# A change to a kernel

A Trainium2 kernel in Tile. Each change is traced through the code before it is run; then its result is given, and at the end why.

## The inputs

From the reference program:

~~~python
D_MODEL = 2048
BATCH = 1
SEQ = 256
DEPTH = 2
N_MEM = 256
GRID_W = 64
HEAD_DIM = 128
MIX_WIDTH = D_MODEL
MEM_HEADS = 4
MEM_WIDTH = MEM_HEADS * HEAD_DIM
TOK_WIDTH = MIX_WIDTH - MEM_WIDTH
CHUNK = 128
A_GROUPS = TOK_WIDTH // HEAD_DIM
A_GROUP_DIM = HEAD_DIM
Q_HEADS = TOK_WIDTH // HEAD_DIM
KV_HEADS = 4
Q_PER_KV = Q_HEADS // KV_HEADS
KV_WIDTH = KV_HEADS * HEAD_DIM
Q_BLOCK = 128
ROPE_THETA = 10000.0
ROPE_PAIRS = HEAD_DIM // 4
D_FF = ((8 * D_MODEL // 3 + 255) // 256) * 256
N_MIXERS = 2
N_A = (DEPTH + 1) // 2
N_B = DEPTH // 2
EPS = 1e-6
kernel_name = "hybrid_gmlp_axial_gqa_memory_encoder"
_drawn_inputs = setup_inputs
def setup_inputs(seed: int = 0) -> dict:
    key = jax.random.key(seed)
    ks = jax.random.split(key, 20)
    f32 = jnp.float32
    def nrm(k, shape, fan_in):
        return jax.random.normal(k, shape, f32) * (fan_in ** -0.5)
    def gain(k, shape):
        return 1.0 + 0.02 * jax.random.normal(k, shape, f32)
    return {
        "x": jax.random.normal(ks[0], (BATCH, SEQ, D_MODEL), f32),
        "mem": jax.random.normal(ks[1], (BATCH, N_MEM, D_MODEL), f32),
        "g_mix": gain(ks[2], (DEPTH, D_MODEL)),
        "g_ffn": gain(ks[3], (DEPTH, D_MODEL)),
        "w_in_a": nrm(ks[4], (N_A, D_MODEL, 2 * TOK_WIDTH + MEM_WIDTH), D_MODEL),
        "g_v_a": gain(ks[5], (N_A, TOK_WIDTH)),
        "w_spatial": nrm(ks[6], (N_A, A_GROUPS, CHUNK, CHUNK), CHUNK),
        "b_spatial": 0.02 * jax.random.normal(ks[7], (N_A, A_GROUPS, CHUNK), f32),
        "w_in_b": nrm(ks[8], (N_B, D_MODEL, TOK_WIDTH + 2 * KV_WIDTH + MEM_WIDTH), D_MODEL),
        "g_q_b": gain(ks[9], (N_B, HEAD_DIM)),
        "g_k_b": gain(ks[10], (N_B, HEAD_DIM)),
        "g_mem": gain(ks[11], (DEPTH, D_MODEL)),
        "w_mem_kv": nrm(ks[12], (DEPTH, D_MODEL, 2 * MEM_WIDTH), D_MODEL),
        "g_mq": gain(ks[13], (DEPTH, HEAD_DIM)),
        "g_mk": gain(ks[14], (DEPTH, HEAD_DIM)),
        "w_out": nrm(ks[15], (DEPTH, MIX_WIDTH, D_MODEL), MIX_WIDTH),
        "w_gate_up": nrm(ks[16], (DEPTH, D_MODEL, 2 * D_FF), D_MODEL),
        "w_down": nrm(ks[17], (DEPTH, D_FF, D_MODEL), D_FF),
    }
def setup_inputs(seed=0):
    import zlib
    import numpy as np
    out = dict(_drawn_inputs(seed))
    spreads = {}
    factors = {'g_mix': 3.162,
     'g_ffn': 3.025,
     'g_v_a': 4.681,
     'b_spatial': 4.845,
     'g_q_b': 8.0,
     'g_k_b': 8.0,
     'g_mem': 8.0,
     'g_mq': 8.0,
     'g_mk': 8.0}
    for name, (base, spread) in spreads.items():
        noise = np.random.default_rng([zlib.crc32(name.encode()), seed]).standard_normal(out[name].shape)
        drawn = base * np.exp(spread * noise) if base else spread * noise
        out[name] = __import__('jax').numpy.asarray(drawn.astype(out[name].dtype))
    for name, factor in factors.items():
        out[name] = (out[name] * factor).astype(out[name].dtype)
    return out
~~~

## The kernel

This version passes the check below.

~~~python
from contextlib import ExitStack
import numpy as np
import concourse.bass as bass
import concourse.tile as tile
from concourse import mybir
from concourse.masks import make_identity
from concourse._compat import with_exitstack
F32 = mybir.dt.float32
F32R = mybir.dt.float32r
AF = mybir.ActivationFunctionType
ALU = mybir.AluOpType
AX = mybir.AxisListType
P = 128
D = 2048
S = 256
DEPTH = 2
HD = 128
TOK = 1536
MEMW = 512
DFF = 5632
GRID_W = 64
ROPE_THETA = 10000.0
EPS = 1e-6
NB = 512
NT = S // P
KD = D // P
KC2 = 2
KC4 = 4
MIX_TILES = 36
FFN_TILES = 26
W_TILES = 3
class Parts:
    def __init__(self):
        self.ap, self.whole = {}, {}
    def put(self, kc, t, hi, lo):
        self.ap[kc, t] = (hi, lo)
    def get(self, kc, t):
        return self.ap[kc, t]
@with_exitstack
def encoder(ctx: ExitStack, tc: tile.TileContext, x, mem, g_mix, g_ffn, w_in_a, g_v_a, w_spatial, b_spatial,
            w_in_b, g_q_b, g_k_b, g_mem, w_mem_kv, g_mq, g_mk, w_out, w_gate_up, w_down, rope_c, rope_s, out):
    nc = tc.nc
    PS = bass.MemoryType.PSUM
    const = ctx.enter_context(tc.tile_pool(name="const", bufs=1))
    xp = ctx.enter_context(tc.tile_pool(name="xp", bufs=1))
    hp = ctx.enter_context(tc.tile_pool(name="hp", bufs=16))
    wp = ctx.enter_context(tc.tile_pool(name="wp", bufs=W_TILES))
    kp = ctx.enter_context(tc.tile_pool(name="kp", bufs=2))
    sp = ctx.enter_context(tc.tile_pool(name="sp", bufs=4))
    dram = ctx.enter_context(tc.tile_pool(name="dram", bufs=1, space=bass.MemoryType.DRAM))
    psa = ctx.enter_context(tc.tile_pool(name="psa", bufs=4, space=PS))
    psm = ctx.enter_context(tc.tile_pool(name="psm", bufs=4, space=PS))
    room = {}
    uid = [0]
    def nm(s):
        uid[0] += 1
        return f"{s}_{uid[0]}"
    def big(dt=F32, shape=None):
        return room["p"].tile(shape or [P, NB], dt, tag="a", name=nm("a"))
    def small(n, long=False):
        return sp.tile([P, n], F32, tag=f"{'r' if long else 's'}{n}", name=nm(f"s{n}"), bufs=8 if long else 6)
    def misc():
        return psm.tile([P, NB], F32, tag="m", name=nm("m"))
    def v4(a):
        return a.rearrange("p (c n) -> p c n", n=P)
    def bcast4(col):
        return col.unsqueeze(2).to_broadcast([P, 4, P])
    junk = kp.tile([P, NB], F32, name="junk", bufs=1)
    clock = [0]
    queue = []
    def later(delay, fn):
        queue.append((clock[0] + delay, len(queue), fn))
    def tick():
        clock[0] += 1
        run_due(clock[0])
    def run_due(until):
        while True:
            due = sorted(q for q in queue if q is not None and q[0] <= until)
            if not due:
                return
            queue[due[0][1]] = None
            due[0][2]()
    def flush():
        run_due(1 << 30)
    ident = const.tile([P, P], F32, name="ident")
    make_identity(nc, ident)
    mhalf = const.tile([P, 8], F32, name="mhalf")
    nc.gpsimd.memset(mhalf, -0.5)
    X = [[xp.tile([P, NB], F32, name=f"x_{t}_{j}") for j in range(4)] for t in range(NT)]
    def load_x(t, j):
        nc.sync.dma_start(X[t][j], x[0, t * P:(t + 1) * P, j * NB:(j + 1) * NB])
    gst, gcol = {}, {}
    def load_gain(kind, g):
        gst[kind] = const.tile([32, P], F32, name=f"gst_{kind}")
        nc.scalar.dma_start(gst[kind], g.rearrange("l (c p) -> (l c) p", p=P))
    def gain_columns(kind):
        gcol[kind] = const.tile([P, 32], F32, name=f"gcol_{kind}")
        gps = misc()
        nc.tensor.transpose(gps[:, :32], gst[kind], ident[:32, :32])
        nc.vector.tensor_copy(gcol[kind], gps[:, :32])
    def gslice(kind, l):
        return gcol[kind][:, 16 * l:16 * l + 16]
    load_gain("mix", g_mix)
    nc.scalar.activation(junk[:, :8], mhalf, AF.Square)
    load_x(0, 0)
    gain_columns("mix")
    bst = const.tile([12, P], F32, name="bst")
    bcol = const.tile([P, 12], F32, name="bcol")
    ghead, rope_t = {}, {}
    def load_tables(l):
        names = [(f"mq{l}", g_mq[l], True), (f"mk{l}", g_mk[l], False)]
        if l:
            names += [("q", g_q_b[0], True), ("k", g_k_b[0], False)]
            r = big()
            for i, (key, src) in enumerate((("c", rope_c), ("s", rope_s))):
                rope_t[key] = v4(r)[:, NT * i:NT * i + NT]
                nc.gpsimd.dma_start(rope_t[key], src.rearrange("(t p) d -> p t d", p=P))
        t = big()
        for i, (key, src, query) in enumerate(names):
            ghead[key] = t[:, i * P:(i + 1) * P]
            nc.gpsimd.dma_start(ghead[key], src.partition_broadcast(P))
            if query:
                nc.gpsimd.tensor_scalar(ghead[key], ghead[key], HD ** -0.5, 0.0, ALU.mult, ALU.add)
    def load_rest_of_constants():
        load_gain("mem", g_mem)
        load_gain("ffn", g_ffn)
        nc.scalar.dma_start(bst, b_spatial[0])
    def columns():
        gain_columns("mem")
        gain_columns("ffn")
        bps = misc()
        nc.tensor.transpose(bps[:, :12], bst, ident[:12, :12])
        nc.vector.tensor_copy(bcol, bps[:, :12])
    def rsqrt_mean(ss, n, width, r=None):
        m = small(n)
        nc.gpsimd.tensor_scalar(m, ss, 1.0 / width, EPS, ALU.mult, ALU.add)
        if r is None:
            r = small(n, long=True)
        nc.gpsimd.tensor_tensor(r, m, mhalf[:, :n], ALU.pow)
        return r
    def split(src, shape):
        hi = big(F32R, shape)
        lo = big(F32R, shape)
        nc.scalar.copy(hi, src)
        nc.vector.tensor_tensor(lo, src, hi.bitcast(F32), ALU.subtract)
        return hi, lo
    def matmul3(out, a, b, start, stop):
        nc.tensor.matmul(out, lhsT=a[0], rhs=b[0], start=start, stop=False)
        nc.tensor.matmul(out, lhsT=a[1], rhs=b[0], start=False, stop=False)
        nc.tensor.matmul(out, lhsT=a[0], rhs=b[1], start=False, stop=stop)
    def transpose4(src, dst):
        for c in range(4):
            nc.tensor.transpose(dst[:, c * P:(c + 1) * P], src[:, c * P:(c + 1) * P], ident)
    def square_sum(src, out):
        nc.scalar.activation(junk, src, AF.Square, accum_out=out)
    def norm_piece(src, t, j, g, parts, keep):
        tp = misc()
        transpose4(src, tp)
        gained(tp, t, j, g, parts, keep)
        return tp
    def kept(dt, shape):
        return hp.tile(shape, dt, tag="h", name=nm("h"))
    def gained(tp, t, j, g, parts, keep):
        hi = keep(F32R, [P, 4, P])
        lo = keep(F32R, [P, 4, P])
        for c in range(4):
            gc = g[:, 4 * j + c:4 * j + c + 1]
            nc.scalar.activation(hi[:, c, :], v4(tp)[:, c, :], AF.Copy, scale=gc)
            nc.vector.scalar_tensor_tensor(lo[:, c, :], v4(tp)[:, c, :], gc, hi[:, c, :].bitcast(F32), ALU.mult,
                                           ALU.subtract)
            parts.put(4 * j + c, t, hi[:, c, :], lo[:, c, :])
        parts.whole[j, t] = hi, lo
    class Norm:
        def __init__(self):
            self.ss = [small(4, long=True) for _ in range(NT)]
        def add(self, src, t, j):
            square_sum(src, self.ss[t][:, j:j + 1])
        def finish(self, out=(None, None)):
            self.r = []
            for t in range(NT):
                tot = small(1)
                nc.vector.tensor_reduce(tot, self.ss[t], AX.X, ALU.add)
                self.r.append(rsqrt_mean(tot, 1, D, out[t]))
    def halves(raw, n, step=KC4):
        hi = wp.tile([P, KC4, NB], F32R, tag="whi", name=nm("whi"))[:, :n]
        lo = wp.tile([P, KC4, NB], F32R, tag="wlo", name=nm("wlo"))[:, :n]
        for c in range(0, n, step):
            cut = slice(c, min(c + step, n))
            nc.scalar.copy(hi[:, cut], raw[:, cut])
            nc.vector.tensor_tensor(lo[:, cut], raw[:, cut], hi[:, cut].bitcast(F32), ALU.subtract)
        return [(hi[:, c, :], lo[:, c, :]) for c in range(n)]
    class Linear:
        def __init__(self, parts, w, n0, nk=KD):
            self.parts, self.w, self.n0, self.left, self.first, self.raw = parts, w, n0, nk, True, {}
            self.acc = [psa.tile([P, NB], F32, tag="acc", name=nm("acc")) for _ in range(NT)]
        def fetch(self, k0, n):
            raw = wp.tile([P, KC4, NB], F32, tag="raw", name=nm("raw"), bufs=3)
            src = self.w[k0 * P:(k0 + n) * P, self.n0:self.n0 + NB]
            nc.sync.dma_start(raw[:, :n], src.rearrange("(c p) n -> p c n", p=P))
            self.raw[k0] = raw
        def run(self, units):
            for k0, n in units:
                if k0 not in self.raw:
                    self.fetch(k0, n)
                raw = self.raw.pop(k0)
                parts = halves(raw[:, :n], n, KC2)
                for s in range(0, n, KC2):
                    m = min(KC2, n - s)
                    self.left -= m
                    for t in range(NT):
                        for c in range(m):
                            matmul3(self.acc[t], self.parts.get(k0 + s + c, t), parts[s + c],
                                    self.first and c == 0, self.left == 0 and c == m - 1)
                    self.first = False
                    tick()
            return self.acc
    kd = [(k, KC4) for k in range(0, KD, KC4)]
    def linear(parts, w, n0, units=kd, nk=KD):
        return Linear(parts, w, n0, nk).run(units)
    def activation_sums(a0, a1):
        q = big(F32, [P, 4, P])
        nc.vector.tensor_tensor(q[:, 0], a1[:, 0], a1[:, 1], ALU.subtract)
        nc.vector.tensor_tensor(q[:, 2], a1[:, 0], a0[:, 0], ALU.subtract)
        nc.vector.tensor_tensor(q[:, 1], a0[:, 0], q[:, 0], ALU.subtract)
        nc.vector.tensor_tensor(q[:, 3], a0[:, 1], q[:, 1], ALU.subtract)
        hi, lo = split(q, [P, 4, P])
        return [(hi[:, i, :], lo[:, i, :]) for i in range(4)]
    class Pair:
        def __init__(self, parts, sums, w, na, nb, order, fast, into=None):
            self.parts, self.sums, self.w, self.na, self.nb, self.into = parts, sums, w, na, nb, into
            self.bank, self.part, self.ready = {}, {}, {}
            self.order, self.fast = order, fast
            some = [i for i in order if i in fast]
            many = len(order) - len(some)
            self.of = {1: len(some), 5: len(some), 6: len(some), 7: len(some), 8: 2 * many}
            self.most = len(some) + 2 * many
            self.inmost = some[-1] if some else None
            self.out = into
        def run(self, follow=None):
            for n, i in enumerate(self.order):
                self.prepare(i)
                if n + 1 < len(self.order):
                    self.prepare(self.order[n + 1])
                elif follow:
                    follow.prepare(follow.order[0])
                (self.seven if i in self.fast else self.eight)(i, *self.ready.pop(i))
                if i == self.inmost:
                    self.inner()
        def prepare(self, i):
            if i in self.ready:
                return
            raw = self.fetch(i)
            self.ready[i] = (raw,)
            if i in self.fast:
                T = room["p"].tile([P, KC4, NB], F32, tag="T", name=nm("T"), bufs=2)
                nc.vector.tensor_tensor(T[:, 0:2], raw[:, 1:4:2], raw[:, 0:1].to_broadcast([P, 2, NB]), ALU.add)
                nc.vector.tensor_tensor(T[:, 2], T[:, 0], raw[:, 3], ALU.add)
                nc.vector.tensor_tensor(T[:, 3], T[:, 2], raw[:, 2], ALU.add)
                self.ready[i] = raw, T
        def fetch(self, i):
            raw = wp.tile([P, KC4, NB], F32, tag="raw", name=nm("raw"), bufs=3)
            rows = slice(2 * i * P, (2 * i + 2) * P)
            for cut, n0 in ((slice(1, 3), self.na), (slice(0, 4, 3), self.nb)):
                nc.sync.dma_start(raw[:, cut], self.w[rows, n0:n0 + NB].rearrange("(c p) n -> p c n", p=P))
            return raw
        def add(self, name, a, b):
            if name not in self.bank:
                self.bank[name] = misc() if name in (1, 5, 6, 7) else psa.tile([P, NB], F32, tag="acc", name=nm("acc"))
                self.part[name] = 0
            self.part[name] += 1
            matmul3(self.bank[name], a, b, self.part[name] == 1, self.part[name] == self.of.get(name, self.most))
        def seven(self, i, raw, T):
            W = halves(raw[:, 1:4], 3)
            V = halves(T, 4)
            get, (q5, s2, q7, q3) = self.parts.get, self.sums[i]
            k0, k1 = 2 * i, 2 * i + 1
            inner = [(1, get(k0, 0), W[0]), (5, q5, V[0]), (7, q7, V[1]), (6, s2, V[2])]
            outer = [(2, get(k1, 0), W[1]), (3, q3, W[2]), (4, get(k1, 1), V[3])]
            if self.bank:
                inner, outer = inner[:1] + outer[:2], inner[1:] + outer[2:]
            for some in (inner, outer):
                for name, a, b in some:
                    self.add(name, a, b)
                tick()
        def eight(self, i, raw):
            done = i == self.order[-1]
            w01, w00, w10, w11 = halves(raw, 4)
            get, k0, k1 = self.parts.get, 2 * i, 2 * i + 1
            for t, names in ((0, (2, 3)), (1, (4, 8))):
                for name, pair in zip(names, ((w00, w10), (w01, w11))):
                    self.add(name, get(k0, t), pair[0])
                    self.add(name, get(k1, t), pair[1])
                if done:
                    self.outer(t)
                tick()
        def inner(self):
            b, o = self.bank, self.into
            e, v, f, y = [room["p"].tile([P, NB], F32, tag=f"e{i}", name=nm("e"), bufs=1) for i in range(4)]
            nc.scalar.copy(e, b[1])
            nc.vector.tensor_tensor(v, b[6], e, ALU.subtract)
            nc.vector.tensor_tensor(f, b[5], v, ALU.add)
            nc.vector.tensor_tensor(v, b[7], v, ALU.add)
            nc.vector.tensor_tensor(y, b[7], f, ALU.add)
            if o:
                for (t, n), x, op in (((0, 0), e, ALU.add), ((0, 1), f, ALU.add), ((1, 0), v, ALU.subtract),
                                      ((1, 1), y, ALU.add)):
                    later(1 + 2 * t + n, lambda o=o[t][n], x=x, op=op: nc.vector.tensor_tensor(o, o, x, op))
            self.out = o or [[e, f], [v, y]]
        def outer(self, t):
            o = self.out
            for n, name in enumerate(((2, 3), (4, 8))[t]):
                op = ALU.subtract if name == 4 and not self.into else ALU.add
                nc.vector.tensor_tensor(o[t][n], self.bank[name], o[t][n], op)
    def head_norm(acc, r, gain, rope=False):
        ss = small(8)
        for t in range(NT):
            for h in range(4):
                hs = slice(h * P, (h + 1) * P)
                nc.scalar.activation(junk[:, hs], acc[t][:, hs], AF.Square, scale=r[t],
                                     accum_out=ss[:, 4 * t + h:4 * t + h + 1])
        rh = rsqrt_mean(ss, 8, HD)
        res = []
        for t in range(NT):
            rr = small(4)
            nc.vector.tensor_scalar(rr, rh[:, 4 * t:4 * t + 4], r[t], None, ALU.mult)
            qn = big()
            for h in range(4):
                hs = slice(h * P, (h + 1) * P)
                nc.vector.scalar_tensor_tensor(qn[:, hs], acc[t][:, hs], rr[:, h:h + 1], gain, ALU.mult, ALU.mult)
            if rope:
                q5 = qn.rearrange("p (n a h e) -> p n a h e", a=2, h=2, e=32)
                t1 = big()
                nc.vector.tensor_tensor(v4(t1), v4(qn), rope_t["c"][:, t, :].unsqueeze(1).to_broadcast([P, 4, P]), ALU.mult)
                t2 = big()
                t25 = t2.rearrange("p (n a h e) -> p n a h e", a=2, h=2, e=32)
                rs4 = rope_t["s"][:, t, :].rearrange("p (a h e) -> p a h e", h=2, e=32)
                for h in range(2):
                    nc.vector.tensor_tensor(t25[:, :, :, h, :], q5[:, :, :, 1 - h, :],
                                            rs4[:, :, h, :].unsqueeze(1).to_broadcast([P, 4, 2, 32]), ALU.mult)
                nc.vector.tensor_tensor(t1, t1, t2, ALU.add)
                qn = t1
            res.append(qn)
        return res
    def heads_T(qn):
        hi = [big(F32R, [P, 2, S]) for _ in range(2)]
        lo = [big(F32R, [P, 2, S]) for _ in range(2)]
        for t in range(NT):
            ts = slice(t * P, (t + 1) * P)
            tp = misc()
            transpose4(qn[t], tp)
            for pr in range(2):
                src = v4(tp)[:, 2 * pr:2 * pr + 2, :]
                nc.scalar.copy(hi[pr][:, :, ts], src)
                nc.vector.tensor_tensor(lo[pr][:, :, ts], src, hi[pr][:, :, ts].bitcast(F32), ALU.subtract)
        return hi, lo
    def attend(qn, waits, keys, values, kv_of, kc0, parts):
        st = {}
        def head(p, h):
            return p[0][h // 2][:, h % 2, :], p[1][h // 2][:, h % 2, :]
        def queries():
            st["qT"] = heads_T(qn)
        def scores(pr):
            for h in (2 * pr, 2 * pr + 1):
                kp_ = head(keys(), kv_of(h))
                qp_ = head(st["qT"], h)
                sc = misc()
                for t in range(NT):
                    ts = slice(t * P, (t + 1) * P)
                    matmul3(sc[:, t * S:(t + 1) * S], (qp_[0][:, ts], qp_[1][:, ts]), kp_, True, True)
                nmx = small(2)
                nc.vector.tensor_reduce(nmx, sc.rearrange("p (t k) -> p t k", t=NT), AX.X, ALU.max, negate=True)
                pe = big()
                sm = small(2)
                for t in range(NT):
                    nc.scalar.activation(pe[:, t * S:(t + 1) * S], sc[:, t * S:(t + 1) * S], AF.Exp,
                                         bias=nmx[:, t:t + 1], accum_out=sm[:, t:t + 1])
                rcp = small(2)
                nc.vector.reciprocal(rcp, sm)
                for t in range(NT):
                    nc.vector.tensor_scalar(pe[:, t * S:(t + 1) * S], pe[:, t * S:(t + 1) * S], rcp[:, t:t + 1], None,
                                            ALU.mult)
                st["p", h] = pe
        def turn(pr):
            for h in (2 * pr, 2 * pr + 1):
                pn = st["p", h]
                pt = misc()
                for t in range(NT):
                    for kc in range(2):
                        nc.tensor.transpose(pt[:, kc * S + t * P:kc * S + (t + 1) * P],
                                            pn[:, t * S + kc * P:t * S + (kc + 1) * P], ident)
                st["t", h] = split(pt, [P, NB])
        def weigh(pr):
            V = values()
            po = misc()
            for hh in range(2):
                h = 2 * pr + hh
                kv = kv_of(h)
                phi, plo = st["t", h]
                for kc in range(2):
                    vhi, vlo = V[kc]
                    vs, ks = slice(kv * P, (kv + 1) * P), slice(kc * S, (kc + 1) * S)
                    matmul3(po[:, hh * S:(hh + 1) * S], (vhi[:, vs], vlo[:, vs]), (phi[:, ks], plo[:, ks]),
                            kc == 0, kc == 1)
            hi, lo = split(po.rearrange("p (h s) -> p h s", h=2), [P, 2, S])
            for hh in range(2):
                for t in range(NT):
                    ts = slice(t * P, (t + 1) * P)
                    parts.put(kc0 + 2 * pr + hh, t, hi[:, hh, ts], lo[:, hh, ts])
        later(waits[0], queries)
        for wait, f in zip(waits[1:], (scores, turn, weigh)):
            for pr in range(2):
                later(wait + pr, lambda f=f, pr=pr: f(pr))
    def scaled(acc, r):
        res = []
        for t in range(NT):
            hi = big(F32R)
            lo = big(F32R)
            nc.scalar.activation(hi, acc[t], AF.Copy, scale=r[t])
            nc.vector.scalar_tensor_tensor(lo, acc[t], r[t], hi.bitcast(F32), ALU.mult, ALU.subtract)
            res.append((hi, lo))
        return res
    memT = [[dram.tile([P, NB], F32, name=f"memT_{t}_{j}") for j in range(4)] for t in range(NT)]
    mem_r = [const.tile([P, 1], F32, name=f"mem_r{t}") for t in range(NT)]
    class Memory:
        def __init__(self, l):
            self.l, self.parts, self.r = l, Parts(), mem_r
            if l == 0:
                self.norm = Norm()
        def prep(self, delay, apart):
            def load(j, t):
                m = big()
                src = memT[t][j] if self.l else mem[0, t * P:(t + 1) * P, j * NB:(j + 1) * NB]
                nc.gpsimd.dma_start(m, src)
                later(3, lambda: piece(m, j, t))
            def piece(m, j, t):
                g = gslice("mem", self.l)
                if self.l:
                    gained(m, t, j, g, self.parts, big)
                    return
                tp = norm_piece(m, t, j, g, self.parts, big)
                raw = big()
                nc.scalar.copy(raw, tp)
                nc.scalar.dma_start(memT[t][j], raw)
                self.norm.add(m, t, j)
                if (j, t) == (3, NT - 1):
                    self.norm.finish(self.r)
            for j in range(4):
                for t in range(NT):
                    later(delay + apart * (NT * j + t), lambda j=j, t=t: load(j, t))
        def keys(self):
            acc = linear(self.parts, w_mem_kv[self.l], 0)
            kn = head_norm(acc, self.r, ghead[f"mk{self.l}"])
            def turn():
                self.kT = heads_T(kn)
            later(4, turn)
        def values(self):
            self.V = scaled(linear(self.parts, w_mem_kv[self.l], NB), self.r)
        def attend(self, acc, r, parts):
            attend(head_norm(acc, r, ghead[f"mq{self.l}"]), (4, 13, 17, 19), lambda: self.kT, lambda: self.V, lambda h: h,
                   TOK // P, parts)
    def add_residual(acc, j, norm, g, parts):
        def turn(t):
            norm_piece(X[t][j], t, j, g, parts, kept)
            norm.add(X[t][j], t, j)
            if j == 3 and t == NT - 1:
                norm.finish()
        for t in range(NT):
            if acc:
                nc.vector.tensor_tensor(X[t][j], acc[t], X[t][j], ALU.add)
            later(1 + t, lambda t=t: turn(t))
    def residual_turns(j, norm, g, parts):
        add_residual(None, j, norm, g, parts)
    hT = Parts()
    norm = Norm()
    for l in range(DEPTH):
        scope = ExitStack()
        room["p"] = scope.enter_context(tc.tile_pool(name=f"mix{l}", bufs=MIX_TILES, reuse_waits="tile"))
        cat = Parts()
        m = Memory(l)
        if l == 0:
            w = w_in_a[0]
            v = [[None] * 3 for _ in range(NT)]
            sb = [[None] * 3 for _ in range(NT)]
            ssv = [small(3, long=True) for _ in range(NT)]
            rv = [None] * NT
            wsT = [None] * 3
            gv = [None] * 3
            def load_spatial(i):
                a = big()
                nc.gpsimd.dma_start(v4(a), w_spatial[0, 4 * i:4 * i + 4].rearrange("g t s -> t g s"))
                gv[i] = big()
                nc.gpsimd.dma_start(gv[i], g_v_a[0, i * NB:(i + 1) * NB].partition_broadcast(P))
                later(2, lambda: turn_spatial(i, a))
            def turn_spatial(i, a):
                tp = misc()
                transpose4(a, tp)
                wsT[i] = big()
                nc.scalar.copy(wsT[i], tp)
            def gate_rms(t):
                tot = small(1)
                nc.vector.tensor_reduce(tot, ssv[t], AX.X, ALU.add)
                rv[t] = rsqrt_mean(tot, 1, TOK)
                for c in range(3):
                    nc.vector.scalar_tensor_tensor(v[t][c], v[t][c], rv[t], gv[c], ALU.mult, ALU.mult)
            def gate(t, c):
                sps = misc()
                for g in range(4):
                    gs = slice(g * P, (g + 1) * P)
                    nc.tensor.matmul(sps[:, gs], lhsT=wsT[c][:, gs], rhs=v[t][c][:, gs], start=True, stop=True)
                sb[t][c] = v[t][c]
                nc.vector.tensor_tensor(v4(sb[t][c]), v4(sps), bcast4(bcol[:, 4 * c:4 * c + 4]), ALU.add)
            def turn_u(us, t, c):
                tp = misc()
                transpose4(us, tp)
                hi, lo = split(v4(tp), [P, 4, P])
                for i in range(4):
                    cat.put(4 * c + i, t, hi[:, i, :], lo[:, i, :])
            def first_piece(j):
                for t in range(NT):
                    norm_piece(X[t][j], t, j, gslice("mix", 0), hT, kept)
            def first_squares(j):
                for t in range(NT):
                    norm.add(X[t][j], t, j)
            lin = Linear(hT, w, TOK)
            lin.fetch(0, 1)
            load_x(1, 0)
            lin.fetch(1, 1)
            first_piece(0)
            lin.run([(0, 1)])
            for t in range(NT):
                load_x(t, 1)
            lin.run([(1, 1), (2, 2)])
            first_piece(1)
            for j in range(1, 4):
                lin.run([(4 * j, KC2)])
                if j < 3:
                    for t in range(NT):
                        load_x(t, j + 1)
                lin.run([(4 * j + 2, KC2)])
                if j < 3:
                    first_piece(j + 1)
            for j in range(4):
                first_squares(j)
            load_rest_of_constants()
            load_tables(0)
            norm.finish()
            acc = lin.acc
            m.prep(1, 2)
            for i in range(3):
                later(10 + i, lambda i=i: load_spatial(i))
            later(0, columns)
            for c in range(3):
                if c:
                    acc = linear(hT, w, TOK + c * NB)
                for t in range(NT):
                    v[t][c] = big()
                    nc.scalar.activation(v[t][c], acc[t], AF.Gelu, scale=norm.r[t])
                    square_sum(v[t][c], ssv[t][:, c:c + 1])
            for t in range(NT):
                gate_rms(t)
                for c in range(3):
                    later(3 + 3 * t + c, lambda t=t, c=c: gate(t, c))
            m.attend(linear(hT, w, 2 * TOK), norm.r, cat)
            m.keys()
            m.values()
            for c in range(3):
                acc = linear(hT, w, c * NB)
                for t in range(NT):
                    u = big()
                    nc.scalar.activation(u, acc[t], AF.Gelu, scale=norm.r[t])
                    nc.vector.tensor_tensor(u, u, sb[t][c], ALU.mult)
                    later(1 + t, lambda u=u, t=t, c=c: turn_u(u, t, c))
        else:
            w = w_in_b[0]
            own = {}
            load_tables(1)
            m.prep(20, 2)
            acc = linear(hT, w, TOK)
            kn = head_norm(acc, norm.r, ghead["k"], True)
            def turn_k(kn=kn):
                own["k"] = heads_T(kn)
            later(7, turn_k)
            own["v"] = scaled(linear(hT, w, TOK + MEMW), norm.r)
            for c in range(3):
                acc = linear(hT, w, c * NB)
                attend(head_norm(acc, norm.r, ghead["q"], True), (7, 8, 11, 13), lambda: own["k"], lambda: own["v"],
                       lambda h, c=c: (4 * c + h) // 3, 4 * c, cat)
            m.attend(linear(hT, w, TOK + 2 * MEMW), norm.r, cat)
            m.keys()
            m.values()
        hF = Parts()
        norm = Norm()
        units = kd if l else [(12, KC4), (0, KC4), (4, KC4), (8, KC4)]
        for j in range(4):
            add_residual(linear(cat, w_out[l], j * NB, units), j, norm, gslice("ffn", l), hF)
        room.pop("p")
        scope.close()
        scope = ExitStack()
        room["p"] = scope.enter_context(tc.tile_pool(name=f"ffn{l}", bufs=FFN_TILES, reuse_waits="tile"))
        sums = {}
        fast = (0, 1, 2)
        def feature_sums(i):
            j, c = i // 2, 2 * (i % 2)
            whole = []
            for t in range(NT):
                hi, lo = hF.whole[j, t]
                a = big(F32, [P, 2, P])
                nc.vector.tensor_tensor(a, hi[:, c:c + 2].bitcast(F32), lo[:, c:c + 2].bitcast(F32), ALU.add)
                whole.append(a)
            sums[i] = activation_sums(*whole)
        for i in fast:
            later(2 + 2 * i, lambda i=i: feature_sums(i))
        hT = Parts()
        next_norm = Norm()
        for chunk in (range(0, 4), range(4, 8), range(8, 11)):
            aT, aS, half = Parts(), {}, {}
            quick = [2 * f + 1 for f in chunk[:2 if chunk[-1] < 10 else l]]
            def turn_a(a, t, f, aT=aT, aS=aS, half=half, quick=quick):
                tp = misc()
                transpose4(a, tp)
                hi, lo = split(v4(tp), [P, 4, P])
                for i in range(4):
                    aT.put(4 * f + i, t, hi[:, i, :], lo[:, i, :])
                i = 2 * f + 1
                if i in quick:
                    half[i, t] = big(F32, [P, 2, P])
                    nc.scalar.copy(half[i, t], v4(tp)[:, 2:4])
                    if t == NT - 1:
                        aS[i] = activation_sums(half[i, 0], half[i, 1])
            pairs = {}
            for f in chunk:
                order, some = ((3, 4, 5, 0, 6, 1, 7, 2), 2) if f == 0 else ((0, 3, 1, 4, 2, 5, 6, 7), 3)
                pairs[f] = Pair(hF, sums, w_gate_up[l], f * NB, DFF + f * NB, order, fast[:some])
            for f, g in pairs.items():
                g.run(pairs.get(f + 1))
                for t in range(NT):
                    a = kp.tile([P, NB], F32, tag="sg", name=nm("sg"), bufs=2)
                    nc.scalar.activation(a, g.out[t][0], AF.Silu, scale=norm.r[t])
                    nc.vector.scalar_tensor_tensor(a, g.out[t][1], norm.r[t], a, ALU.mult, ALU.mult)
                    later(3 + t if f == chunk[-1] else 12 + t, lambda a=a, t=t, f=f: turn_a(a, t, f))
            last = chunk[-1] == 10
            every = [2 * f + c for f in chunk for c in range(2)]
            slow = [i for i in every if i not in quick]
            pairs = []
            for jj in range(2):
                order = list(slow)
                for n, i in enumerate(quick):
                    order.insert(2 * n + (0 if jj and not last else 2), i)
                into = [[X[t][2 * jj + n] for n in range(2)] for t in range(NT)]
                pairs.append(Pair(aT, aS, w_down[l], 2 * jj * NB, (2 * jj + 1) * NB, order, quick, into))
            for jj, g in enumerate(pairs):
                g.run(None if jj else pairs[1])
                for j in (2 * jj, 2 * jj + 1):
                    if last and l < DEPTH - 1:
                        residual_turns(j, next_norm, gslice("mix", l + 1), hT)
                    elif last:
                        for t in range(NT):
                            parts = 2 if j == 3 and t == NT - 1 else 1
                            for i in range(parts):
                                cs = slice(i * NB // parts, (i + 1) * NB // parts)
                                eng = nc.scalar if i else nc.sync
                                eng.dma_start(out[0, t * P:(t + 1) * P, j * NB + cs.start:j * NB + cs.stop],
                                              X[t][j][:, cs])
        norm = next_norm
        room.pop("p")
        scope.close()
    flush()
def rope_tables():
    n = HD // 4
    rows, cols = np.divmod(np.arange(S), GRID_W)
    freqs = np.float32(ROPE_THETA) ** (-np.arange(n, dtype=np.float32) / np.float32(n))
    ar = rows.astype(np.float32)[:, None] * freqs
    ac = cols.astype(np.float32)[:, None] * freqs
    c = np.concatenate([np.cos(ar), np.cos(ar), np.cos(ac), np.cos(ac)], axis=-1)
    s = np.concatenate([-np.sin(ar), np.sin(ar), -np.sin(ac), np.sin(ac)], axis=-1)
    return c.astype(np.float32), s.astype(np.float32)
_INS = ["x", "mem", "g_mix", "g_ffn", "w_in_a", "g_v_a", "w_spatial", "b_spatial", "w_in_b", "g_q_b", "g_k_b",
        "g_mem", "w_mem_kv", "g_mq", "g_mk", "w_out", "w_gate_up", "w_down"]
def kernel(**inputs):
    import concourse.bacc as bacc
    from concourse.bass_utils import run_bass_kernel_spmd
    nc = bacc.Bacc("TRN2", target_bir_lowering=False, num_devices=1)
    given = {name: np.ascontiguousarray(inputs[name]) for name in _INS}
    given["rope_c"], given["rope_s"] = rope_tables()
    arrays, args = {}, []
    for name, a in given.items():
        arrays[f"in_{name}"] = a
        args.append(nc.dram_tensor(f"in_{name}", a.shape, mybir.dt.from_np(a.dtype), kind="ExternalInput").ap())
    args.append(nc.dram_tensor("out_0", (1, S, D), F32, kind="ExternalOutput").ap())
    with tile.TileContext(nc, schedule_with_timeline_sim=True) as tc:
        encoder(tc, *args)
    res = run_bass_kernel_spmd(nc, [arrays], core_ids=[0])
    return res.results[0]["out_0"]
~~~

## The check

Each version is built for the chip and then run in the instruction-level simulator with its race detector on. The run must end, and the outputs must be finite and agree with the reference within bounds. A version can fail by a data race, a semaphore race, a deadlock, NaN or inf, wrong values, a read of memory that it has not written, or a refusal by the build. The simulator fills memory that was never written with NaN and refuses most reads of bytes that still belong to an earlier tile. Tile gives a tile its slot at its first write; tiles of one tag take their slots in the order in which the code first writes them, while other ready work may be reordered; a deadlock over slots is found when the kernel is built.

## Change 1, to the kernel above

~~~diff
--- before.py
+++ after.py
@@ -31,11 +31,13 @@
 W_TILES = 3
 class Parts:
     def __init__(self):
-        self.ap, self.whole = {}, {}
+        self.ap, self.two = {}, {}
     def put(self, kc, t, hi, lo):
         self.ap[kc, t] = (hi, lo)
     def get(self, kc, t):
         return self.ap[kc, t]
+    def put_pair(self, i, t, hi, lo):
+        self.two[i, t] = hi, lo
 @with_exitstack
 def encoder(ctx: ExitStack, tc: tile.TileContext, x, mem, g_mix, g_ffn, w_in_a, g_v_a, w_spatial, b_spatial,
             w_in_b, g_q_b, g_k_b, g_mem, w_mem_kv, g_mq, g_mk, w_out, w_gate_up, w_down, rope_c, rope_s, out):
@@ -169,7 +171,8 @@
             nc.vector.scalar_tensor_tensor(lo[:, c, :], v4(tp)[:, c, :], gc, hi[:, c, :].bitcast(F32), ALU.mult,
                                            ALU.subtract)
             parts.put(4 * j + c, t, hi[:, c, :], lo[:, c, :])
-        parts.whole[j, t] = hi, lo
+        for c in range(2):
+            parts.put_pair(2 * j + c, t, hi[:, 2 * c:2 * c + 2], lo[:, 2 * c:2 * c + 2])
     class Norm:
         def __init__(self):
             self.ss = [small(4, long=True) for _ in range(NT)]
@@ -189,6 +192,13 @@
             nc.scalar.copy(hi[:, cut], raw[:, cut])
             nc.vector.tensor_tensor(lo[:, cut], raw[:, cut], hi[:, cut].bitcast(F32), ALU.subtract)
         return [(hi[:, c, :], lo[:, c, :]) for c in range(n)]
+    def halves_of(blocks):
+        hi = wp.tile([P, KC4, NB], F32R, tag="whi", name=nm("whi"))
+        lo = wp.tile([P, KC4, NB], F32R, tag="wlo", name=nm("wlo"))
+        for c, b in enumerate(blocks):
+            nc.scalar.copy(hi[:, c], b)
+            nc.vector.tensor_tensor(lo[:, c], b, hi[:, c].bitcast(F32), ALU.subtract)
+        return [(hi[:, c, :], lo[:, c, :]) for c in range(len(blocks))]
     class Linear:
         def __init__(self, parts, w, n0, nk=KD):
             self.parts, self.w, self.n0, self.left, self.first, self.raw = parts, w, n0, nk, True, {}
@@ -225,6 +235,14 @@
         nc.vector.tensor_tensor(q[:, 3], a0[:, 1], q[:, 1], ALU.subtract)
         hi, lo = split(q, [P, 4, P])
         return [(hi[:, i, :], lo[:, i, :]) for i in range(4)]
+    def pair_sums(parts, i):
+        whole = []
+        for t in range(NT):
+            hi, lo = parts.two[i, t]
+            a = big(F32, [P, 2, P])
+            nc.vector.tensor_tensor(a, hi.bitcast(F32), lo.bitcast(F32), ALU.add)
+            whole.append(a)
+        return activation_sums(*whole)
     class Pair:
         def __init__(self, parts, sums, w, na, nb, order, fast, into=None):
             self.parts, self.sums, self.w, self.na, self.nb, self.into = parts, sums, w, na, nb, into
@@ -252,10 +270,16 @@
             raw = self.fetch(i)
             self.ready[i] = (raw,)
             if i in self.fast:
-                T = room["p"].tile([P, KC4, NB], F32, tag="T", name=nm("T"), bufs=2)
-                nc.vector.tensor_tensor(T[:, 0:2], raw[:, 1:4:2], raw[:, 0:1].to_broadcast([P, 2, NB]), ALU.add)
-                nc.vector.tensor_tensor(T[:, 2], T[:, 0], raw[:, 3], ALU.add)
-                nc.vector.tensor_tensor(T[:, 3], T[:, 2], raw[:, 2], ALU.add)
+                if room["T"]:
+                    T = room["p"].tile([P, KC4, NB], F32, tag="T", name=nm("T"), bufs=2)
+                    nc.vector.tensor_tensor(T[:, 0:2], raw[:, 1:4:2], raw[:, 0:1].to_broadcast([P, 2, NB]), ALU.add)
+                    T = [T, *(T[:, c] for c in range(KC4))]
+                else:
+                    T = [None, *(big() for _ in range(KC4))]
+                    for c in range(2):
+                        nc.vector.tensor_tensor(T[1 + c], raw[:, 1 + 2 * c], raw[:, 0], ALU.add)
+                nc.vector.tensor_tensor(T[3], T[1], raw[:, 3], ALU.add)
+                nc.vector.tensor_tensor(T[4], T[3], raw[:, 2], ALU.add)
                 self.ready[i] = raw, T
         def fetch(self, i):
             raw = wp.tile([P, KC4, NB], F32, tag="raw", name=nm("raw"), bufs=3)
@@ -271,7 +295,7 @@
             matmul3(self.bank[name], a, b, self.part[name] == 1, self.part[name] == self.of.get(name, self.most))
         def seven(self, i, raw, T):
             W = halves(raw[:, 1:4], 3)
-            V = halves(T, 4)
+            V = halves(T[0], 4) if T[0] is not None else halves_of(T[1:])
             get, (q5, s2, q7, q3) = self.parts.get, self.sums[i]
             k0, k1 = 2 * i, 2 * i + 1
             inner = [(1, get(k0, 0), W[0]), (5, q5, V[0]), (7, q7, V[1]), (6, s2, V[2])]
@@ -295,7 +319,8 @@
                 tick()
         def inner(self):
             b, o = self.bank, self.into
-            e, v, f, y = [room["p"].tile([P, NB], F32, tag=f"e{i}", name=nm("e"), bufs=1) for i in range(4)]
+            e, v, f, y = [room["p"].tile([P, NB], F32, tag=f"e{i}", name=nm("e"), bufs=1) if room["T"] else big()
+                          for i in range(4)]
             nc.scalar.copy(e, b[1])
             nc.vector.tensor_tensor(v, b[6], e, ALU.subtract)
             nc.vector.tensor_tensor(f, b[5], v, ALU.add)
@@ -402,9 +427,10 @@
                     matmul3(po[:, hh * S:(hh + 1) * S], (vhi[:, vs], vlo[:, vs]), (phi[:, ks], plo[:, ks]),
                             kc == 0, kc == 1)
             hi, lo = split(po.rearrange("p (h s) -> p h s", h=2), [P, 2, S])
-            for hh in range(2):
-                for t in range(NT):
-                    ts = slice(t * P, (t + 1) * P)
+            for t in range(NT):
+                ts = slice(t * P, (t + 1) * P)
+                parts.put_pair(kc0 // 2 + pr, t, hi[:, :, ts], lo[:, :, ts])
+                for hh in range(2):
                     parts.put(kc0 + 2 * pr + hh, t, hi[:, hh, ts], lo[:, hh, ts])
         later(waits[0], queries)
         for wait, f in zip(waits[1:], (scores, turn, weigh)):
@@ -458,23 +484,20 @@
         def attend(self, acc, r, parts):
             attend(head_norm(acc, r, ghead[f"mq{self.l}"]), (4, 13, 17, 19), lambda: self.kT, lambda: self.V, lambda h: h,
                    TOK // P, parts)
-    def add_residual(acc, j, norm, g, parts):
+    def add_residual(wait, j, norm, g, parts):
         def turn(t):
             norm_piece(X[t][j], t, j, g, parts, kept)
             norm.add(X[t][j], t, j)
             if j == 3 and t == NT - 1:
                 norm.finish()
         for t in range(NT):
-            if acc:
-                nc.vector.tensor_tensor(X[t][j], acc[t], X[t][j], ALU.add)
-            later(1 + t, lambda t=t: turn(t))
-    def residual_turns(j, norm, g, parts):
-        add_residual(None, j, norm, g, parts)
+            later(wait + 1 + t, lambda t=t: turn(t))
     hT = Parts()
     norm = Norm()
     for l in range(DEPTH):
         scope = ExitStack()
         room["p"] = scope.enter_context(tc.tile_pool(name=f"mix{l}", bufs=MIX_TILES, reuse_waits="tile"))
+        room["T"] = False
         cat = Parts()
         m = Memory(l)
         if l == 0:
@@ -513,6 +536,8 @@
                 tp = misc()
                 transpose4(us, tp)
                 hi, lo = split(v4(tp), [P, 4, P])
+                for i in range(2):
+                    cat.put_pair(2 * c + i, t, hi[:, 2 * i:2 * i + 2], lo[:, 2 * i:2 * i + 2])
                 for i in range(4):
                     cat.put(4 * c + i, t, hi[:, i, :], lo[:, i, :])
             def first_piece(j):
@@ -590,24 +615,27 @@
             m.values()
         hF = Parts()
         norm = Norm()
-        units = kd if l else [(12, KC4), (0, KC4), (4, KC4), (8, KC4)]
-        for j in range(4):
-            add_residual(linear(cat, w_out[l], j * NB, units), j, norm, gslice("ffn", l), hF)
+        cat_sums = {i: pair_sums(cat, i) for i in (0, 1, 2)}
+        orders = ((2, 3, 0, 4, 1, 5, 6, 7), (2, 3, 0, 4, 1, 5, 6, 7)) if l else \
+            ((6, 0, 7, 1, 3, 2, 4, 5), (6, 7, 0, 3, 1, 2, 4, 5))
+        pairs = []
+        for jj in range(2):
+            into = [[X[t][2 * jj + n] for n in range(2)] for t in range(NT)]
+            fast = (0, 1) if jj or l else (0, 1, 2)
+            pairs.append(Pair(cat, cat_sums, w_out[l], 2 * jj * NB, (2 * jj + 1) * NB, orders[jj], fast, into))
+        for jj, g in enumerate(pairs):
+            g.run(None if jj else pairs[1])
+            for n in range(2):
+                add_residual(2 * n, 2 * jj + n, norm, gslice("ffn", l), hF)
         room.pop("p")
         scope.close()
         scope = ExitStack()
         room["p"] = scope.enter_context(tc.tile_pool(name=f"ffn{l}", bufs=FFN_TILES, reuse_waits="tile"))
+        room["T"] = True
         sums = {}
         fast = (0, 1, 2)
         def feature_sums(i):
-            j, c = i // 2, 2 * (i % 2)
-            whole = []
-            for t in range(NT):
-                hi, lo = hF.whole[j, t]
-                a = big(F32, [P, 2, P])
-                nc.vector.tensor_tensor(a, hi[:, c:c + 2].bitcast(F32), lo[:, c:c + 2].bitcast(F32), ALU.add)
-                whole.append(a)
-            sums[i] = activation_sums(*whole)
+            sums[i] = pair_sums(hF, i)
         for i in fast:
             later(2 + 2 * i, lambda i=i: feature_sums(i))
         hT = Parts()
@@ -629,7 +657,7 @@
                         aS[i] = activation_sums(half[i, 0], half[i, 1])
             pairs = {}
             for f in chunk:
-                order, some = ((3, 4, 5, 0, 6, 1, 7, 2), 2) if f == 0 else ((0, 3, 1, 4, 2, 5, 6, 7), 3)
+                order, some = ((2, 3, 4, 0, 5, 1, 6, 7), 2) if f == 0 else ((0, 3, 1, 4, 2, 5, 6, 7), 3)
                 pairs[f] = Pair(hF, sums, w_gate_up[l], f * NB, DFF + f * NB, order, fast[:some])
             for f, g in pairs.items():
                 g.run(pairs.get(f + 1))
@@ -652,7 +680,7 @@
                 g.run(None if jj else pairs[1])
                 for j in (2 * jj, 2 * jj + 1):
                     if last and l < DEPTH - 1:
-                        residual_turns(j, next_norm, gslice("mix", l + 1), hT)
+                        add_residual(0, j, next_norm, gslice("mix", l + 1), hT)
                     elif last:
                         for t in range(NT):
                             parts = 2 if j == 3 and t == NT - 1 else 1
~~~

### Trace

1. Hunks in order.
- `Parts`: `whole` becomes `two`, filled by `put_pair(i, t, hi, lo)`.
- `gained`: two `put_pair` calls per (j, t) replace the `whole` entry.
- `halves_of`: new; one `whi` and one `wlo` tile, filled from up to four separate blocks.
- `pair_sums`: new; five tag-"a" tiles per call.
- `prepare`: T is either the old tile or four `big()` tiles, chosen by `room["T"]`.
- `seven`: V comes from `halves` or `halves_of`.
- `inner`: e, v, f, y come from the `e{i}` tags or from `big()`.
- `attend.weigh` and `turn_u`: `put_pair` for `cat`.
- `add_residual`: takes a wait instead of acc; `residual_turns` is gone.
- `room["T"]` is set False in mix and True in ffn.
- The `w_out` product becomes two `Pair`s with `into=X`, with new orders.
- `feature_sums` calls `pair_sums`; the order for f == 0 changes.

2. Names and indices. Does every reader of `two` find its key? `gained` stores 2j+c with blocks 2c, 2c+1, which are features 4j+2c and 4j+2c+1, so pair i holds kc 2i, 2i+1. `turn_u` stores 2c+i over blocks 2i, 2i+1: kc 4c+2i, 4c+2i+1. `weigh` stores kc0//2+pr for kc0+2pr+hh: for memory, kc0 = 12 gives 6 and 7. All agree with `k0, k1 = 2 * i, 2 * i + 1`. No reader of `whole` is left, and no caller of `residual_turns`.

3. Is `cat.two[0..2]` written in trace order before `cat_sums`? Layer 0: c = 0 and c = 1 queue `turn_u` at 1+t, and the next `linear` gives 8 ticks, so pairs 0–3 exist. Only c = 2 (pairs 4, 5) is pending. Layer 1: query group c = 2 ends its linear 8 ticks before memory's T, and its weigh at +13, +14 falls at T+5, T+6. `m.keys` and `m.values` add 16 ticks, so pairs 0–5 exist at T+16. Closed for both layers.

4. Are the `eight` operands present? Layer 0 starts with 6, from memory attention queued 40 ticks earlier with a last wait of 20. Pairs 4, 5 come at positions 6, 7, after ticks +1, +2 ran `turn_u`. Layer 1 uses 6, 7 last; weigh is at T+19 and T+20, and eights 2 and 3 bring the clock from T+16 to T+20. `get` is called inside `eight`, not in `prepare`, so no KeyError.

5. PSUM tag "m" has 4 slots, and a `Pair` holds all four as banks 1, 5, 6, 7 from its first seven until `inner`. Any `misc()` traced between them would need a fifth.
- Layer 0, pair 0, order (6,0,7,1,3,2,4,5): eight(6) ticks +1, +2 run both `turn_u`; seven(0) starts after. Nothing else is queued.
- Layer 0, pair 1, order (6,7,0,3,1,...): residual turns have waits 1, 2 for n = 0 and 3, 4 for n = 1; eights 6 and 7 give exactly four ticks, then seven(0).
- Layer 1, pair 0, order (2,3,0,4,1,...): memory turn at T+17, +18 and weigh at T+19, +20 run in the four ticks of 2 and 3. Seven(0) follows.
- Layer 1, pair 1: again four ticks for four turns.
- FFN f == 0, order (2,3,4,0,5,1,6,7): turns for j = 2, 3 at +1..+4; the first seven comes after six ticks. `feature_sums` takes no misc bank.
No misc call falls inside an open group.

6. FFN f == 0 data. Eights 2 and 3 read kc 4–7, j = 1, normalised during the second `w_out` pair. Eight 4 reads kc 8, 9, j = 2, made at +1, +2. Sums 0 and 1 are made at +2 and +4, before sevens 0 and 1; pairs 6, 7 (j = 3) come last. `norm.finish` runs at +4, before `norm.r` is used.

7. Tag "psa" has 4 slots: banks 2, 3, 4, 8. The last `linear`'s acc tiles are read before the pair by Gelu or `scaled`. Pair 1's first adds wait on `outer(0)` and `outer(1)` of pair 0, which are earlier in trace order. No cycle.

8. Counts for start and stop. Layer 0 pair 0: three fast, five slow; `of` gives 3 for the inner banks, 10 for bank 8, `most` = 13. Seven adds once to banks 2, 3, 4, eight twice: 3+10 = 13. The other pairs have two fast, six slow: 2, 12, 14. `inmost` = some[-1] is 2 in layer 0 pair 0 and 1 elsewhere, the last fast index in each order. Each order ends with a slow index, so `done` reaches `outer`.

9. Tag "a", 36 slots, counted as tiles whose last access lies ahead in trace order. Layer 0 at the pair: 8 cat tiles for c = 0, 1, 4 memory cat tiles, 2 pending u = 14. The sums leave 6, so 20, with a peak of at most 14+4+5 = 23. `prepare(0)` gives 24; `turn_u` gives 26, peak at most 27. Each T set is released by its seven before the next is made, and `inner` adds 4 after sums 2 are done. All stay under 30.

10. Layer 1 at T+16: 12 cat, 4 pe, 4 V = 20. Sums: two pairs are used, so 24; pair 2's are written and never read, which at worst counts as 2 more, 26. Turn adds 8 and frees 4: 30. `prepare(0)` is traced before eight(3), adding 4: 34 even in the pessimistic count, 32 in the other. Then weigh(0) finishes four probability tiles before its split takes two, and weigh(1) the same, freeing V. Could the split of the second head in turn peak higher? Before `prepare(0)` the count is at most 31. It never passes 36, so no slot cycle appears.

11. Tags `raw`, `whi`, `wlo` have 3 slots each. `prepare` keeps at most the current and next raw. Seven takes two weight tiles of each kind, W and V, as `halves(T, 4)` took; `halves_of` fills all four blocks it returns.

12. Values of T. Old: T0 = raw1+raw0, T1 = raw3+raw0, T2 = T0+raw3, T3 = T2+raw2. New, shifted by one: T[1+c] = raw[1+2c]+raw0, T[3] = T[1]+raw3, T[4] = T[3]+raw2. Same. In the list form the unpacking finishes before T is rebound.

13. Residual. With `into`, `inner` queues the X updates at K+1..K+4. Layer 0 pair 0 has exactly four ticks left (eights 4 and 5); the (1,1) add runs on the last tick, after `outer(1)`. Both are adds on X by VectorE and commute in meaning, with Tile ordering the tile's accesses. Turns are queued afterwards, so norms see full X. The sign: X − v + bank 4, the form already in `outer`. The mix pool closes after these updates; pending turns use `kept` and `misc`, not its tiles.

14. Operand legality. `hi[:, :, ts]` is [P,2,P] with step S, partitions in dim 0, and a same-size bitcast. All pair_sums inputs lie in SBUF on VectorE, starting at partition 0. `inner` still gives each VectorE operation a single PSUM operand, within the limit the Trainium skill's PSUM page states. No new pool or larger tag, so space does not grow.

15. Weighing. The riskiest places are the misc banks held open while layer 1's memory attention finishes, closed by eights 2 and 3 preceding 0 in `orders`, and the 34-of-36 slot count in step 10. Neither breaks on the printed lines; the forecast is a pass, with a residual doubt about slot handling.

Verdict before the run: it passes the check (chance of passing: 88 in 100).

### Result

The version passed the check.

## Why change 1 passed

A near version deadlocked:

~~~text
DeadlockException: Deadlock detected!
Tile raw_1806_10331 (needed by I-10332, InstDMACopy from kernel.py::288) is waiting for a slot of tag 'raw' of pool 'wp' (bufs=3); all of that tag's slots are held by raw_1787_10215, raw_1794_10254, raw_1799_10292.
Tile m_1784_10198 (needed by I-10199, InstMatmult from kernel.py::150) is waiting for a slot of tag 'm' of pool 'psm' (bufs=4); all of that tag's slots are held by m_1777_10156, m_1781_10183, m_1782_10187, m_1783_10191.
If the tiles on a line above must be live at the same time, raise bufs= for their tag or give some of them another tag.
  line 718, in kernel: with tile.TileContext(nc, schedule_with_timeline_sim=True) as tc:
~~~

From that version to this one:

~~~diff
--- before.py
+++ after.py
@@ -617,10 +617,10 @@
         norm = Norm()
         cat_sums = {i: pair_sums(cat, i) for i in (0, 1, 2)}
-        orders = ((3, 0, 4, 1, 5, 2, 6, 7), (3, 4, 0, 5, 1, 2, 6, 7)) if l else \
+        orders = ((2, 3, 0, 4, 1, 5, 6, 7), (2, 3, 0, 4, 1, 5, 6, 7)) if l else \
             ((6, 0, 7, 1, 3, 2, 4, 5), (6, 7, 0, 3, 1, 2, 4, 5))
         pairs = []
         for jj in range(2):
             into = [[X[t][2 * jj + n] for n in range(2)] for t in range(NT)]
-            fast = (0, 1) if jj else (0, 1, 2)
+            fast = (0, 1) if jj or l else (0, 1, 2)
             pairs.append(Pair(cat, cat_sums, w_out[l], 2 * jj * NB, (2 * jj + 1) * NB, orders[jj], fast, into))
         for jj, g in enumerate(pairs):
~~~

The weakest place is the count of `psm` banks, 4 slots of tag "m", in layer 1's first `w_out` pair. Banks 1, 5, 7 and 6 occupy all four slots until `inner`. Memory attention, queued at clock T, still owes its two `turn` calls at T+17 and T+18 and its two `weigh` calls at T+19 and T+20, and the pair starts at T+16.

With `orders` beginning `(2, 3, 0, ...` and `fast = (0, 1) if jj or l else (0, 1, 2)`, pairs 2 and 3 both go through `eight`. Their four ticks run all four calls before `seven(0)` opens a bank.

The near version began `(3, 0, ...`, so one `eight` gave two ticks and both `weigh` calls fell inside `seven(0)`. The printed names fit, by recount: m_1777 is bank 1. The first tick's `weigh` takes 1778 to 1780. m_1781 to m_1783 are banks 5, 7 and 6. m_1784 is the second `weigh`'s `po`, a fifth bank. Its slot would come only from `inner`, after `seven(2)`.

The wait for raw_1806 is likely a consequence: the held raws match pairs 1, 5 and 2, and raw_1806 is pair 6. The deciding rule is first-write slot order, which the check states: in tag "a" pair 1's T tiles are first written after the second `weigh`'s split tiles, which need `po`, so `seven(1)`, `seven(2)` and `inner` cannot run and free the four slots of tag "m", which the code and the message give.

On a chip. No chip run of this version is shown, and a pass in the simulator leaves that open.

The trace in hindsight. The forecast was right. Step 5 decided it, by counting ticks before the first `seven`; the near run confirms that risk. Step 5 is false in one phrase: "Any `misc()` traced between them would need a fifth". After an earlier `eight`, `if self.bank:` opens only bank 1 before the first tick, so a `misc()` at that tick takes a second slot; the fifth came at the next tick. The conclusion of step 5 stands. Steps 3, 4, 6, 8, 9 and 10 recount correctly, including, for layer 1's first `w_out` pair, the pessimistic peak of 34 of 36 in tag "a". The result settles the doubt in step 15 about slot handling for the build.

To carry over. When a product that holds every slot of a PSUM tag is moved to where deferred calls are still queued, count the ticks before it opens its last bank against the due clock of each queued call that takes the same tag.
